# A change to a kernel

A Trainium2 kernel in Tile. Each change is traced through the code before it is run; then its result is given, and at the end why.

## The inputs

From the reference program:

~~~python
D_MODEL = 2048
BATCH = 1
SEQ = 256
DEPTH = 1
N_HEADS = 16
QK_NOPE_DIM = 128
ROPE_DIM = 64
V_HEAD_DIM = 128
Q_LORA_RANK = 512
KV_LORA_RANK = 512
MLA_WIDTH = N_HEADS * V_HEAD_DIM
CONV_WIDTH = D_MODEL
CONV_K = 3
ROPE_THETA = 10000.0
RMS_EPS = 1e-6
BLOCK_Q = 128
IN_SPLIT = [
    Q_LORA_RANK,
    KV_LORA_RANK,
    ROPE_DIM,
    MLA_WIDTH,
    CONV_WIDTH,
    CONV_WIDTH,
    CONV_WIDTH,
    CONV_WIDTH,
    D_MODEL,
    D_MODEL,
]
IN_TOTAL = sum(IN_SPLIT)
kernel_name = "hybrid_mla_shortconv_gated_merge"
_drawn_inputs = setup_inputs
def setup_inputs(seed: int = 0) -> dict:
    key = jax.random.key(seed)
    ks = jax.random.split(key, 16)
    f32 = jnp.float32
    def w(k, shape, fan_in):
        return jax.random.normal(k, shape, f32) * (fan_in ** -0.5)
    def gain(k, n):
        return 1.0 + 0.02 * jax.random.normal(k, (n,), f32)
    x = jax.random.normal(ks[0], (BATCH, SEQ, D_MODEL), f32)
    start = jax.random.randint(ks[1], (BATCH, 1), 0, 1024, dtype=jnp.int32)
    positions = start + jnp.arange(SEQ, dtype=jnp.int32)[None, :]
    return {
        "x": x,
        "positions": positions,
        "pre_norm_g": gain(ks[2], D_MODEL),
        "w_in": w(ks[3], (D_MODEL, IN_TOTAL), D_MODEL),
        "q_a_norm_g": gain(ks[4], Q_LORA_RANK),
        "w_q_b": w(ks[5], (Q_LORA_RANK, N_HEADS * (QK_NOPE_DIM + ROPE_DIM)), Q_LORA_RANK),
        "kv_a_norm_g": gain(ks[6], KV_LORA_RANK),
        "w_kv_b": w(ks[7], (KV_LORA_RANK, N_HEADS * (QK_NOPE_DIM + V_HEAD_DIM)), KV_LORA_RANK),
        "conv_w": w(ks[8], (CONV_K, CONV_WIDTH), CONV_K),
        "w_o_mla": w(ks[9], (MLA_WIDTH, D_MODEL), MLA_WIDTH),
        "w_o_conv": w(ks[10], (CONV_WIDTH, D_MODEL), CONV_WIDTH),
        "w_out": w(ks[11], (D_MODEL, D_MODEL), D_MODEL),
        "post_norm_g": gain(ks[12], D_MODEL),
    }
def setup_inputs(seed=0):
    import zlib
    import numpy as np
    out = dict(_drawn_inputs(seed))
    spreads = {}
    factors = {'q_a_norm_g': 8.0, 'kv_a_norm_g': 8.0, 'post_norm_g': 4.103}
    for name, (base, spread) in spreads.items():
        noise = np.random.default_rng([zlib.crc32(name.encode()), seed]).standard_normal(out[name].shape)
        drawn = base * np.exp(spread * noise) if base else spread * noise
        out[name] = __import__('jax').numpy.asarray(drawn.astype(out[name].dtype))
    for name, factor in factors.items():
        out[name] = (out[name] * factor).astype(out[name].dtype)
    return out
~~~

## The kernel

This version passes the check below. Parts that the changes do not touch are left out, as marked.

~~~python
import math
from contextlib import ExitStack
import numpy as np
import concourse.bass as bass
import concourse.tile as tile
from concourse import mybir
from concourse._compat import with_exitstack
from concourse.masks import make_causal_mask, make_identity
F32 = mybir.dt.float32
F32R = mybir.dt.float32r
I32 = mybir.dt.int32
AF = mybir.ActivationFunctionType
ALU = mybir.AluOpType
PSUM = bass.MemoryType.PSUM
P = 128
S = 256
NT = S // P
D = 2048
KD = D // P
H = 16
DN = 128
DR = 64
DV = 128
R = 512
KR = R // P
HG = 2
NG = H // HG
HV = 4
NV = H // HV
EPS = 1e-6
SCALE = 1.0 / math.sqrt(DN + DR)
MASKED = -3e38
UNIT = 2048
LINE = 32
HALF = UNIT // 2
SQ = S // 4
XW = S + R
PAIRS = KD // 2
FAST = (0, 3, 5, 7)
PV = {}
_at = 0
for _name, _n in (
    ("pre_g", KD), ("q_g", KR), ("kv_g", KR),
    ("freq", 1), ("sign", 1),
):
    PV[_name] = (_at, _n)
    _at += _n
PV_N = _at
def _two_pi():
    from fractions import Fraction
    return Fraction("6.28318530717958647692528676655900576839433879875021164195")
def _parts_exact(bits, n):
    from fractions import Fraction
    x = _two_pi()
    out = []
    for _ in range(n):
        e = math.frexp(float(x))[1]
        q = Fraction(2) ** (e - bits)
        c = (x / q).__floor__() * q
        out.append(float(c))
        x -= c
    return out
FINE = _parts_exact(9, 7)
COARSE = _parts_exact(16, 3)
_terms = [(2.0**29 * c, 0, c) for c in FINE] + [(2.0**14 * c, 1, c) for c in FINE]
TERMS = [(w, c) for m, w, c in sorted(_terms, reverse=True) if m > 2.0**-29]
@with_exitstack
def tile_layer(ctx: ExitStack, tc: tile.TileContext, xw, w0, xb, x, pos, pvec, post_g, wc, wz, wcv, wkr, wqk, wqr, wv, cwr, wd, wp, wo, out):
    nc = tc.nc
    def matmul(*a, **kw):
        return tc.keep_in_program_order(nc.tensor.matmul(*a, **kw))
    const = ctx.enter_context(tc.tile_pool(name="const", bufs=1))
    top = ctx.enter_context(tc.tile_pool(name="top", bufs=1, side="right"))
    ssq = top.tile([P, NT, LINE // 2], F32, name="ssq")
    part = top.tile([P, LINE], F32, name="part")[:, :NT]
    row_s = [top.tile([P, LINE], F32, name=f"fss{t}")[:, :1] for t in range(NT)]
    row_r = [top.tile([P, LINE], F32, name=f"frr{t}")[:, :1] for t in range(NT)]
    ident = top.tile([P, P], F32, name="ident")
    top.tile([P, 184 - P], F32, name="top_pad")
    wpool = ctx.enter_context(tc.tile_pool(name="wpool", bufs=1))
    psum = ctx.enter_context(tc.tile_pool(name="psum", bufs=1, space=PSUM))
    dram = ctx.enter_context(tc.tile_pool(name="dram", bufs=1, space=bass.MemoryType.DRAM))
    plan = []
    def add(ap, width=UNIT):
        plan.append((ap, width))
        return len(plan) - 1
    u_qa = [add(xw[i - 3] if i > 2 else None, 2 * XW) for i in range(KD // 2)]
    u_ckv = [add(wc[k]) for k in range(4)]
    u_kr = add(wkr, HALF)
    u_gate, u_head, u_grp = [[0] * 4 for _ in range(NV)], [[0] * 4 for _ in range(H)], {}
    made = {h: [] for h in range(H)}
    for h in range(H):
        g, second = divmod(h, HG)
        if g + 1 < NG:
            made[h].append(("a" if second else "r", g + 1))
    first = [("a", 0), ("r", 0), ("v", 0)]
    order = []
    for h in range(H):
        if h % HV == 0:
            order += [("z", 4 * (h // HV) + i) for i in range(3)]
            order += [("v", h // HV)] if h else []
            order += [("z", 4 * (h // HV) + 3)]
        order += (first if h == 0 else []) + [(h, 0), (h, 1), (h, 2)] + made[h] + [(h, 3)]
    for i, j in order:
        if i == "z":
            u_gate[j // 4][j % 4] = add(wz[j // 4, j % 4])
        elif i in ("a", "r", "v"):
            u_grp[i, j] = add({"a": wqk, "r": wqr, "v": wv}[i][j], R if i == "r" else UNIT)
        else:
            u_head[i][j] = add(wcv[i, j])
    pair_order = {(n, c): list(range(PAIRS)) for n in range(4) for c in range(2)}
    pair_order[0, 0] = [1, 2, 4, 0, 6, 3, 5, 7]
    for b in ((1, 0), (1, 1)):
        pair_order[b] = [0, 1, 3, 2, 5, 4, 7, 6]
    pair_order[2, 1] = [0, 1, 2, 4, 3, 6, 5, 7]
    pair_order[3, 0] = [0, 1, 3, 4, 2, 6, 5, 7]
    pair_order[3, 1] = [0, 1, 3, 4, 2, 6, 5, 7]
    fast = {(n, c): FAST[: {(0, 0): 2, (0, 1): 3}.get((n, c), 4)] for n in range(2) for c in range(2)}
    fast.update({(n, c): (4, 6) if n == 2 else (2, 5) for n in (2, 3) for c in range(2)})
    u_d, seven = {}, set()
    for n in range(4):
        for c in range(2):
            for k in pair_order[n, c]:
                u_d[n, c, k] = add(wd[n, c, k])
                if k in fast[n, c]:
                    seven.add(u_d[n, c, k])
    out_fast = (5, 7)
    u_pair, u_out = {}, {}
    for k in range(PAIRS):
        u_pair[k] = add(wp[k])
        if k == PAIRS // 2 - 1:
            u_out.update({(2, kk): add(wo[0, kk]) for kk in (0, 1)})
    seven.update(u_pair[k] for k in out_fast)
    u_out.update({(2, kk): add(wo[0, kk]) for kk in (2, 3)})
    u_out.update({(3, kk): add(wo[1, kk]) for kk in range(4)})
    raws, splits, early = {}, {}, {}
    done = {"raw": 0, "split": 0}
    def load_raw(i):
        ap, w = plan[i]
        t = early.get(i)
        if t is None:
            t = wpool.tile([P, UNIT], F32, name=f"raw{i}", tag="raw", bufs=3)
        if i == 0:
            pieces = [(S, XW, w0), (XW, 2 * XW, xb[0])]
        elif i in (1, 2):
            pieces = [(j * XW, (j + 1) * XW, xb[2 * i - 1 + j]) for j in range(2)]
        else:
            pieces = [(0, w, ap)]
        for a, b, piece in pieces:
            nc.sync.dma_start(out=t[:, a:b], in_=piece)
        raws[i] = t
        if i == u_qa[5]:
            tc.keep_in_program_order(nc.sync.dma_start(out=tables_pi, in_=pos))
        if i == u_ckv[1]:
            tc.keep_in_program_order(nc.sync.dma_start(out=x_tok, in_=x))
    def split_unit(i):
        t, w = raws.pop(i), plan[i][1]
        parts = []
        if i == u_kr:
            t = t[:, :w].rearrange("p (k c) -> p k c", k=KD)
            for h in range(2):
                both = wpool.tile([P, HALF], F32R, name=f"whi{i}_{h}", tag="whi", bufs=5)
                both = both[:, :].rearrange("p (k j c) -> p k j c", k=KD // 2, j=2)
                ks = slice(h * KD // 2, (h + 1) * KD // 2)
                split_act(both[:, :, 0], both[:, :, 1], t[:, ks])
                parts.append(both.rearrange("p k j c -> p k (j c)"))
            splits[i] = parts
            return
        if i <= u_qa[-1]:
            hi, lo = (wpool.tile([P, HALF], F32R, name=f"{o}{i}", tag=o, bufs=5) for o in ("whi", "wlo"))
            for j in range(2):
                k, o = 2 * i + j, j * XW
                src = x_first if k == 0 else t[:, o : o + S]
                split_scaled(x_both, src, k)
                split_act(hi[:, j * R : (j + 1) * R], lo[:, j * R : (j + 1) * R], t[:, o + S : o + XW], True)
            splits[i] = [(hi, lo)]
            return
        if i in seven:
            splits[i] = split_seven(i, t)
            return
        for h in range(0, w, HALF):
            n = min(HALF, w - h)
            if u_out[3, 0] <= i < u_out[3, 3]:
                pool = op if i == u_out[3, 0] else op_w
                hi, lo = (pool.tile([P, HALF], F32R, name=f"w{o}{i}_{h}") for o in ("hi", "lo"))
            else:
                hi = wpool.tile([P, HALF], F32R, name=f"whi{i}_{h}", tag="whi", bufs=5)
                lo = wpool.tile([P, HALF], F32R, name=f"wlo{i}_{h}", tag="wlo", bufs=5)
            split_act(hi[:, :n], lo[:, :n], t[:, h : h + n], i == u_head[0][1], i in (u_grp["r", 0], u_grp["v", 0], u_head[0][0]))
            parts.append((hi, lo))
        splits[i] = parts
    def split_seven(i, t):
        hi, lo = (wpool.tile([P, HALF], F32R, name=f"{o}{i}", tag=o, bufs=5) for o in ("whi", "wlo"))
        hi2, lo2 = part_hi(f"ph{i}"), part_lo(f"pl{i}")
        ta, tb = (sums(f"ts{i}_{j}") for j in range(2))
        ha, hb = (sums_hi(f"th{i}_{j}") for j in range(2))
        la, lb = (sums_lo(f"tl{i}_{j}") for j in range(2))
        plus = lambda o, a, b: nc.vector.tensor_tensor(o, a, b, op=ALU.add)
        two = lambda a: a.rearrange("p (j c) -> p j c", j=2)
        plus(two(ta[:, :]), two(t[:, :HALF]), t[:, 3 * R :].unsqueeze(1).to_broadcast([P, 2, R]))
        plus(tb[:, :R], ta[:, :R], t[:, R:HALF])
        plus(tb[:, R:], tb[:, :R], t[:, HALF : 3 * R])
# ... lines 203 to 205 left out
        split_act(hb[:, :], lb[:, :], tb[:, :])
        f = lambda a: (a[:, :R], a[:, R:])
        (b11, b22), (t1, t3), (t2, t4) = (list(zip(f(h), f(l))) for h, l in ((hi, lo), (ha, la), (hb, lb)))
        return {"b11": b11, "b22": b22, "b21": (hi2[:, :], lo2[:, :]), "t1": t1, "t2": t2, "t3": t3, "t4": t4}
    def ahead(i, raw=3, split=1):
        while done["raw"] < min(i + raw, len(plan)):
            load_raw(done["raw"])
            done["raw"] += 1
        while done["split"] < min(i + 1 + split, len(plan)):
            while done["raw"] <= done["split"]:
                load_raw(done["raw"])
                done["raw"] += 1
            split_unit(done["split"])
            done["split"] += 1
    def take(i):
        ahead(i)
        parts = splits.pop(i)
        if i in seven:
            return parts
        def piece(j, n):
            o = j * n
            h, o = o // HALF, o % HALF
            return parts[h][0][:, o : o + n], parts[h][1][:, o : o + n]
        return piece
    def bank(name, tag="mm", bufs=4):
        return psum.tile([P, 512], F32, name=name, tag=tag, bufs=bufs)
    def product(ps, a, b, first, last):
        (ah, al), (bh, bl) = a, b
        matmul(ps, ah, bh, start=first, stop=False)
        matmul(ps, ah, bl, start=False, stop=False)
        matmul(ps, al, bh, start=False, stop=last)
    def first_parts(blocks):
        for ps, w, both, first, _ in blocks:
            matmul(ps[:, :], w[0], both, start=first, stop=False)
    def second_parts(blocks):
        for ps, w, both, _, last in blocks:
            matmul(ps[:, :S], w[1], both[:, :S], start=False, stop=last)
    def split_act(hi, lo, src, keep=False, later=False):
        a = nc.scalar.activation(hi, src, AF.Copy)
        b = nc.vector.tensor_tensor(lo, src, hi.bitcast(F32), op=ALU.subtract)
        if keep:
            tc.keep_in_program_order(a)
        if keep or later:
            tc.keep_in_program_order(b)
    pv = const.tile([P, -(-PV_N // LINE) * LINE + S], F32, name="pv")
    nc.scalar.dma_start(out=pv[:, :], in_=pvec)
    x_first = pv[:, -(-PV_N // LINE) * LINE :]
    def col(name, k=0):
        o, _ = PV[name]
        return pv[:, o + k : o + k + 1]
    mhalf = const.tile([P, 1], F32, name="mhalf")
    nc.gpsimd.memset(mhalf[:, :], -0.5)
    hpi = const.tile([P, 1], F32, name="hpi")
    nc.gpsimd.memset(hpi[:, :], math.pi / 2)
    warm = const.tile([P, 1], F32, name="warm")
# ... lines 261 to 265 left out
    const.tile([P, LINE - 8 + 112], F32, name="const_pad")
    low = const.tile([P, HALF], F32, name="low", tag="low", bufs=1)
    cos_t, sin_t, r_x = (low[:, i * S : (i + 1) * S] for i in range(3))
    r_both = const.tile([P, LINE], F32, name="r_both")
    nc.gpsimd.memset(r_both[:, :], 0.0)
    r_col, r_sq = r_both[:, :NT], r_both[:, NT : 2 * NT]
    main = ctx.enter_context(ExitStack())
    hp = main.enter_context(tc.tile_pool(name="hp", bufs=1))
    x_both = hp.tile([P, KD, 2 * S], F32R, name="x_both")
    mix = {k: hp.tile([P, 2, 4 * P], F32R, name=f"mix{k}") for k in FAST[:2]}
    qa_parts = [hp.tile([P, 2, 2 * S], F32R, name=f"qa{i}", tag=f"qa{i}", bufs=1) for i in range(2)]
    cstack, astack = (main.enter_context(ExitStack()) for _ in range(2))
    cv_pool = cstack.enter_context(tc.tile_pool(name="cv_pool", bufs=1, side="right"))
    cv_f = cv_pool.tile([P, KD, S], F32, name="cv_f")
    at_pool = astack.enter_context(tc.tile_pool(name="at_pool", bufs=1, side="right"))
    at_f = at_pool.tile([P, H, S], F32, name="at_f")
    lstack, bstack = (main.enter_context(ExitStack()) for _ in range(2))
    lp = lstack.enter_context(tc.tile_pool(name="lp", bufs=1, side="right"))
    bp = bstack.enter_context(tc.tile_pool(name="bp", bufs=1, side="right"))
    ckv_both = bp.tile([P, KR, 2 * S], F32R, name="ckv")
    def qa(k):
        return qa_parts[k // 2][:, k % 2]
    def ckv(k):
        return ckv_both[:, k]
    kr = bp.tile([P, 2, S], F32R, name="kr")
    mask = bp.tile([P, 3 * P], F32, name="mask")
# ... lines 292 to 300 left out
    def temp(name, shape=(P, S), dt=F32, bufs=2, tag=None):
        tag, n = tag or name.rstrip("0123456789_"), shape[-1]
        if n % LINE == 0:
            return (lp if tag in ("cw", "mv1x", "mv2x") else bp).tile(list(shape), dt, name=name, tag=tag, bufs=bufs)
        return bp.tile([P, -(-n // LINE) * LINE], dt, name=name, tag=tag, bufs=bufs)[:, :n]
    def turned(src, via, n, far=None, queue=nc.gpsimd):
# ... lines 307 to 309 left out
        if far is None:
            far = dram.tile([P, P * n], F32, name="far", tag=f"far{n}", bufs=4)[:, :]
        def go():
            f = far.rearrange("(q y) (i m) -> i y q m", q=4, i=4)
            for i in range(4):
                m = via[32 * i : 32 * i + 32, :].rearrange("y (q m) -> y q m", q=4)
                tc.keep_in_program_order(queue.dma_start(out=f[i], in_=m))
        def come(dst):
            tc.keep_in_program_order(queue.dma_start(out=dst, in_=far))
        return go, come
    def by_rows(t, n):
        return t.rearrange("p (i k x) -> p k i x", i=4, k=n)
    def quarters(t):
        return t.rearrange("p k (i x) -> p k i x", i=4)
    def split_scaled(dst, src, k):
        if k < 2:
            a = nc.vector.tensor_scalar(dst[:, k, :S], src, col("pre_g", k), None, op0=ALU.mult)
        else:
            a = nc.scalar.activation(dst[:, k, :S], src, AF.Copy, scale=col("pre_g", k))
        tc.keep_in_program_order(a)
        tc.keep_in_program_order(
            nc.vector.scalar_tensor_tensor(
                dst[:, k, S:], src, col("pre_g", k), dst[:, k, :S].bitcast(F32), op0=ALU.mult, op1=ALU.subtract
            )
        )
    def squares(name, chunks):
        ss = temp(f"ss_{name}", (P, NT), tag="rms_s")
        for t, (src, junk) in enumerate(chunks):
            a = nc.scalar.activation(junk, src, AF.Square, accum_out=ss[:, t : t + 1])
            if name == "x":
                tc.keep_in_program_order(a)
        return ss
    def inverse_root(r, v):
        tc.keep_in_program_order(
            nc.gpsimd.tensor_tensor(r, v, mhalf[:, :].to_broadcast([P, NT]), op=ALU.pow)
        )
    def input_norm():
# ... lines 347 to 354 left out
        far = dram.tile([NT, S // NT], F32, name="far_r")
        rows_of = rt[:, :].rearrange("(q y) x -> y q x", q=4)
        for t in range(NT):
            tc.keep_in_program_order(
                nc.gpsimd.dma_start(out=far[t, :].rearrange("(q x) -> q x", q=4), in_=rows_of[t])
            )
        return lambda: tc.keep_in_program_order(
            nc.gpsimd.dma_start(out=r_x[:, :], in_=far[:, :].rearrange("t s -> (t s)").unsqueeze(0).to_broadcast([P, S]))
        )
    def whole(dst, ps):
        t = temp("half")
        nc.scalar.activation(t[:, :], ps[:, S:], AF.Copy)
        nc.vector.tensor_tensor(dst, ps[:, :S], t[:, :], op=ALU.add)
    def rows(dst):
        tc.keep_in_program_order(nc.vector.tensor_tensor(dst, dst, r_x[:, :], op=ALU.mult))
# ... lines 370 to 373 left out
        def scale(*a, **kw):
            tc.keep_in_program_order(nc.gpsimd.tensor_scalar(*a, **kw))
        def minus(*a):
            tc.keep_in_program_order(nc.gpsimd.tensor_tensor(*a, op=ALU.subtract))
        tc.keep_in_program_order(nc.gpsimd.tensor_copy(y[:, :], pi[:, :]))
        scale(r[:, :], y[:, :], col("freq"), None, op0=ALU.mult)
        def less(r, n, c):
            scale(y[:, :], n[:, :], c, None, op0=ALU.mult)
            minus(r[:, :], r[:, :], y[:, :])
# ... lines 383 to 411 left out
    def rope(src, dst, keep=False):
        a, b = temp("rp_a", bufs=1), temp("rp_b", bufs=1)
        first = nc.vector.tensor_tensor(a[:, :], src, cos_t[:, :], op=ALU.mult)
        if keep:
            tc.keep_in_program_order(first)
        for q in range(4):
            i, o = slice(32 * q, 32 * q + 32), slice(32 * (q ^ 1), 32 * (q ^ 1) + 32)
            nc.vector.tensor_tensor(b[o, :], src[i, :], sin_t[i, :], op=ALU.mult)
        nc.vector.tensor_tensor(dst, a[:, :], b[:, :], op=ALU.add)
    def latent_products(pss, k, w, wk):
        cols = [x_both[:, k, o : o + P] for o in (0, P, S, S + P)]
        wh, wl_ = w(wk, R)
        for i, ws, first, last in ((0, wh, True, False), (2, wh, False, False), (0, wl_, False, True)):
            for t in range(NT):
                matmul(
                    pss[t][:, :], cols[i + t], ws, start=first and k == 0, stop=last and k == KD - 1
                )
    def latent_norm(name, pss, then=None):
# ... lines 430 to 438 left out
        far = dram.tile([P, NT * R], F32, name=f"far_{name}")
        for t in range(NT):
            nc.scalar.activation(f[:, t, :], pss[t][:, :], AF.Copy, scale=r[:, t : t + 1])
            go, _ = turned(f[:, t, :], temp("cw", (P, 512), bufs=2), 4, far[:, t * R : (t + 1) * R], nc.sync)
            go()
        return lambda: tc.keep_in_program_order(
            nc.sync.dma_start(out=f, in_=far[:, :].rearrange("p (t c) -> p t c", t=NT))
        )
    def latent_split(name, both, g):
        f = lat_f[name].rearrange("p t (i k x) -> p k t i x", i=4, k=KR)
        for k in range(KR):
            hi, lo = (both(k)[:, o : o + S].rearrange("p (t i x) -> p t i x", t=NT, i=4) for o in (0, S))
            tc.keep_in_program_order(nc.scalar.activation(hi, f[:, k], AF.Copy, scale=col(g, k)))
            tc.keep_in_program_order(
                nc.vector.scalar_tensor_tensor(lo, f[:, k], col(g, k), hi.bitcast(F32), op0=ALU.mult, op1=ALU.subtract)
            )
# ... lines 455 to 474 left out
    ahead(u_kr)
    w = splits.pop(u_kr)
    ps = bank("kr")
    for k in range(KD):
# ... lines 479 to 485 left out
    def key_rope():
        rows(kr_f)
        rope(kr_f, kr_f, True)
        split_act(kr[:, 0, :], kr[:, 1, :], kr_f)
    def pair(name, shape, bufs=1):
        return [temp(f"{name}_{n}", shape, F32R, bufs, tag=f"{name}_{n}") for n in ("hi", "lo")]
# ... lines 492 to 499 left out
        def rest():
            second_parts(blocks)
            for ps in pss:
                f = temp("f")
                whole(f[:, :], ps)
                yield f
        return rest
    def group_a(g, together=False):
        w = take(u_grp["a", g])
        q = narrow([f"qn{g}_{j}" for j in range(HG)], w, 0, qa)
        keys = lambda: narrow([f"kn{g}_{j}" for j in range(HG)], w, HG, ckv)
        k = keys() if together else None
        yield
# ... lines 513 to 522 left out
    def group_r(g):
        kw = {} if g else {"tag": "cv", "bufs": 2}
        rest = narrow([f"qr{g}"], take(u_grp["r", g]), 0, qa, **kw)
        yield
        qr = temp("qr", (P, HG, S), F32R)
        (f,) = rest()
        rope(f[:, :], f[:, :])
        for j in range(HG):
            own, other = (slice(DR * i, DR * i + DR) for i in (j, 1 - j))
            split_act(qr[own, j, :], qr[other, j, :], f[own, :], g == 0)
        groups["r", g] = qr
    def group_v(v):
        vv = pair("vv", (P, NT, HV * DV))
        w = take(u_grp["v", v])
        for t in range(NT):
            ps = bank(f"vv{v}_{t}")
            for k in range(KR):
                c = [ckv(k)[:, o + t * P : o + (t + 1) * P] for o in (0, S)]
                product(ps[:, :], c, w(k, HV * DV), k == 0, k == KR - 1)
            split_act(vv[0][:, t, :], vv[1][:, t, :], ps[:, :], v == 0)
        groups["v", v] = vv
        yield
    def mixed(dst, blocks, raw):
        (a11, a21), (a12, a22) = blocks
        m7, m5, m6, m3 = (
            raw[:, j * P : (j + 1) * P].rearrange("p (i x) -> p i x", i=a11.shape[1]) if len(a11.shape) == 3 else raw[:, j * P : (j + 1) * P]
            for j in range(4)
        )
        minus = lambda o, a, b: nc.vector.tensor_tensor(o, a, b, op=ALU.subtract)
        minus(m7, a21, a11)
        minus(m5, a21, a22)
        minus(m6, a11, m5)
        minus(m3, a12, m6)
        split_act(dst[:, 0, :], dst[:, 1, :], raw)
    def mixed_x(dst, k, rows, raw):
        xs = [rows(j) for j in range(2)]
        for j, x in enumerate(xs):
            h, l = (x_both[:, 2 * k + j, o : o + S].bitcast(F32) for o in (0, S))
            nc.vector.tensor_tensor(x, h, l, op=ALU.add)
        mixed(dst, [[x[:, t * P : (t + 1) * P] for t in range(NT)] for x in xs], raw)
    def make(i, j, *more):
        return {"a": group_a, "r": group_r, "v": group_v}[i](j, *more)
    def finish_all(*steps):
        for g in steps:
            for _ in g:
                pass
    def scores(h):
# ... lines 570 to 580 left out
        for i in range(2):
            mm(o, qr[:, j, t1], kr[:, i, :], start=False, stop=i == 1)
        return lambda behind: softmax(h, sc, behind)
    def softmax(h, sc, behind):
        if h == 0:
# ... lines 586 to 611 left out
        go()
        return p, lambda: come(p[:, :])
    def turn(p):
        pt = temp("pt", (P, 2, 3 * P), F32R, 1)
        hi, lo = (pt[:, j : j + 1, :].rearrange("p o (k q) -> p (o k) q", k=3) for j in range(2))
        split_act(quarters(hi), quarters(lo), by_rows(p[:, :], 3), True)
        return pt
    def values(h, pt):
# ... lines 620 to 629 left out
        mm(both[:, :, P:], vv[0][:, 1, vs], pt[:, :, S:], start=False, stop=True)
        at = at_t[:, h // HV, :, :].rearrange("p t (i k x) -> p t i k x", i=4, k=HV)[:, :, :, j, :]
        f = temp("f")
        whole(f[:, :], o)
        nc.vector.tensor_tensor(at, f[:, :].rearrange("p (t i x) -> p t i x", t=NT, i=4), at, op=ALU.mult)
    at_t = at_f[:, :, :].rearrange("p (v t k) s -> p v t (k s)", v=NV, t=NT)
    z_ps = {}
    def quarter(pss, w, i):
        for t in range(NT):
            for k4 in range(4):
                k = 4 * i + k4
                a = [x_both[:, k, o + t * P : o + (t + 1) * P] for o in (0, S)]
                product(pss[t][:, :], a, w(k4, 512), k == 0, k == KD - 1)
    def gates(v, i):
        if i == 0:
            z_ps["now"] = [bank(f"z{v}_{t}") for t in range(NT)]
        quarter(z_ps["now"], take(u_gate[v][i]), i)
    def gates_done(v):
        for t in range(NT):
            ps, g, r = z_ps["now"][t], at_t[:, v, t, :], r_col[:, t : t + 1]
            nc.scalar.activation(g, ps[:, :], AF.Sigmoid, scale=r)
            now = nc.vector.scalar_tensor_tensor(g, ps[:, :], r, g, op0=ALU.mult, op1=ALU.mult)
            if v == 0:
                tc.keep_in_program_order(now)
    def gates_turn(v, t):
        g = at_t[:, v, t, :]
        go, come = turned(g, temp("cw", (P, 512), bufs=2), 4)
        go()
        return lambda: come(g)
    cv_t = cv_f[:, :, :].rearrange("p (j t k) s -> p j t (k s)", j=4, t=NT)
    cv_ps = {}
    def channels(h, i):
        if i == 0:
            cv_ps["now"] = [bank(f"cv{h}_{t}", tag="cv", bufs=2) for t in range(NT)]
        quarter(cv_ps["now"], take(u_head[h][i]), i)
        if i == 3:
            channels_done(*divmod(h, 4))
    def channels_done(j, n):
        for t in range(NT):
            ps, r = cv_ps["now"][t], r_col[:, t : t + 1]
            w, u = cv_w[:, t, :], cv_t[:, j, t, :]
            if n == 0:
                nc.scalar.activation(u, ps[:, :], AF.Copy, scale=r)
# ... lines 673 to 681 left out
    def channels_join(j, t):
        u, w = cv_t[:, j, t, :], cv_w[:, t, :]
        nc.vector.tensor_tensor(u, u, w, op=ALU.mult)
        via = temp("cw", (P, 512), bufs=2) if t else temp("mv2", (P, 512), bufs=1, tag="mv2x")
        go, come = turned(u, via, 4)
        go()
        return lambda: come(u)
    def taps(j, t):
        u, parts = cv_t[:, j, t, :], []
        def bring(dst, src):
            tc.keep_in_program_order(nc.gpsimd.dma_start(out=dst, in_=src))
        for d in (1, 2):
            m = temp(f"mv{d}", (P, 512), bufs=1, tag=f"mv{d}x")
            if t:
                bring(m[:d, :], cv_t[P - d :, j, 0, :])
            else:
                tc.keep_in_program_order(nc.gpsimd.memset(m[:d, :], 0.0))
            bring(m[d:, :], u[: P - d, :])
            parts.append(m[:, :])
        def tap(d):
            cw = temp("cw", (P, 512), bufs=2)
            bring(cw[:, :], cwr[2 - d : 3 - d, 512 * j : 512 * (j + 1)].to_broadcast([P, 512]))
            return cw
        def join(dst, a, b, op):
            tc.keep_in_program_order(nc.vector.tensor_tensor(dst, a, b, op=op))
        cws = [tap(d) for d in (1, 2)]
        yield
        for a, cw in zip(parts, cws):
            join(a, a, cw[:, :], ALU.mult)
        join(parts[0], parts[0], parts[1], ALU.add)
# ... lines 712 to 716 left out
    cv_w = bp.tile([P, NT, 512], F32, name="cv_w")
    tap, coming, ps_by_head = None, [], {}
    def arrive():
        coming.pop(0)()
    def score(h, later=False):
        made_here = scores(h)
        def rest():
            ps_by_head[h], come = made_here(later)
            coming.append(come)
        return rest if later else rest()
    for h in range(H):
        v, at = divmod(h, HV)
        if at == 0:
            for i in range(4):
                gates(v, i)
                if v == 0 and i == 0:
                    ckv_come()
                elif v == 0 and i == 1:
                    next(table_parts)
                    key_rope()
                elif v == 0 and i == 2:
                    latent_split("qa", qa, "q_g")
                elif v and i == 0:
                    arrive()
                elif v and i == 1:
                    pt = turn(ps_by_head.pop(h - 1))
                    next(tap)
                elif v and i == 2:
                    o = values(h - 1, pt)
                    next(o)
# ... lines 747 to 763 left out
        if h == 0:
            score(h)
        if at in (1, 3) and h < H - 1:
            arrive()
        if at == 0:
# ... lines 769 to 773 left out
        else:
            pt = turn(ps_by_head.pop(h - 1))
        if h == H - 2:
            score(h + 1)
        if h == 3 * HV + 1:
            mix[FAST[2]] = const.tile([P, 2, 4 * P], F32R, name=f"mix{FAST[2]}", tag="low", bufs=1)
        if v and at == 1:
            k = FAST[v - 1]
            mixed_x(mix[k], k, lambda j: temp("f")[:, :], temp("cw", (P, 512), bufs=2)[:, :])
        if h == H - 2:
            k = FAST[3]
            mix[k] = hp.tile([P, 2, 4 * P], F32R, name=f"mix{k}", tag="qa0", bufs=1)
            mixed_x(mix[k], k, lambda j: temp("f")[:, :], temp("cg", (P, 512), bufs=1)[:, :])
        if at == 2 or h == H - 1:
            next(tap)
# ... lines 789 to 796 left out
        if not at:
            arrive()
            if v:
                coming.append(channels_join(v - 1, 0))
        ahead_by_one = at in (0, 2) and h < H - 2
        if ahead_by_one:
            rest = score(h + 1, later=True)
        finish_all(*steps[::-1])
        if h == H - 1:
            pt = turn(ps_by_head.pop(h))
        channels(h, 3)
        if ahead_by_one:
            rest()
        if at == 2 or h == H - 1:
            next(tap)
        while len(coming) > ahead_by_one and h < H - 1:
            arrive()
        if h == H - 1:
# ... lines 815 to 817 left out
        if at == 1:
            tap = taps(v, 1)
            next(tap)
        elif at == 3 and h + 1 < H or h == H - 2:
            tap = taps(v, 0)
            next(tap)
    coming.append(channels_join(3, 0))
    while coming:
        arrive()
    bstack.close()
    spool = ctx.enter_context(ExitStack())
    sp = spool.enter_context(tc.tile_pool(name="sp", bufs=1))
    def ring(tag, dt, size=HALF, bufs=2):
        return lambda name: sp.tile([P, size], dt, name=name, tag=tag, bufs=bufs)
    sums, sums_hi, sums_lo = (ring(tag, dt) for tag, dt in (("ts", F32), ("th", F32R), ("tl", F32R)))
    for r in (sums, sums_hi):
        r("home")
    gate = [[None] * NT for _ in range(2)]
    def gate_tile(n, t):
        gate[n][t] = sp.tile([P, D], F32, name=f"g{n}_{t}")
# ... lines 838 to 843 left out
    def at_place(k):
        return x_both, k
    cv_first, cv_stack = {}, main.enter_context(ExitStack())
    def cv_place(k):
        return (cv_first["area"], k) if k < 8 else (x_both, k - 8)
    def m_place(k):
        return x_both, (k + 8) % KD
    def part_of(place):
        def part(k, t):
            area, k = place(k)
            return tuple(area[:, k, o + t * P : o + (t + 1) * P] for o in (0, S))
        return part
    x_part, cv_part, m_part = part_of(at_place), part_of(cv_place), part_of(m_place)
    def split_turned(src, place, c, t):
        area, k = place(4 * c)
        hi, lo = (area[:, k : k + 4, o + t * P : o + (t + 1) * P] for o in (0, S))
        split_act(quarters(hi), quarters(lo), by_rows(src, 4), True)
    def split_group(place, src, c):
        for t in range(NT):
            split_turned(src[:, c, t, :], place, c, t)
    def mixed_turned(dst, src, k):
        c, k = divmod(k, 2)
        rows = [by_rows(src(c, t), 4) for t in range(NT)]
        mixed(dst, [[x[:, 2 * k + j] for x in rows] for j in range(2)], const.tile([P, HALF], F32, name=f"xm{c}{k}", tag="low", bufs=1)[:, : 4 * P])
    def columns(c, j):
        return slice((2 * c + j) * R, (2 * c + j + 1) * R)
    def block(n, c, part, mix, between, outs=None):
        small = [("st", 1), ("o", 1), ("cv", 2), ("cv", 2)]
        homes = {False: [("mm", 4)] * 4, True: small}
        sums_at = n < 2 or c == 1
        q = {}
        for at, names in ((not sums_at, ("p2", "q3", "q4", "d22")), (sums_at, ("p1", "q5", "q7", "q6"))):
            for name, (tag, bufs) in zip(names, homes[at]):
                q[name] = bank(f"{name}_{n}{c}", tag=tag, bufs=bufs)
        order, quick = pair_order[n, c], fast[n, c]
        mix_part = lambda k, j: tuple(mix[k][:, o, j * P : (j + 1) * P] for o in range(2))
        calls = []
        for k in order:
            if k in quick:
                for name, a, b in (
                    ("p1", part(2 * k, 0), "b11"), ("q5", mix_part(k, 1), "t1"), ("q7", mix_part(k, 0), "t3"),
                    ("q6", mix_part(k, 2), "t2"), ("p2", part(2 * k + 1, 0), "b21"), ("q3", mix_part(k, 3), "b22"),
                    ("q4", part(2 * k + 1, 1), "t4"),
                ):
                    calls.append((k, name, a, b))
            else:
                for name, t, j in (("p2", 0, 0), ("q3", 0, 1), ("q4", 1, 0), ("d22", 1, 1)):
                    for i in range(2):
                        calls.append((k, name, part(2 * k + i, t), {(0, 0): 0, (1, 1): 1, (1, 0): 2, (0, 1): 3}[i, j]))
        firsts, lasts = {}, {}
        for at, (k, name, a, b) in enumerate(calls):
            firsts.setdefault(name, at)
            lasts[name] = at
        tt = lambda o, a, b, op=ALU.add: nc.vector.tensor_tensor(o, a, b, op=op)
        def first_sums(outs):
            ev = hp.tile([P, 2 * R], F32, name=f"ev_{n}{c}", tag="qa1", bufs=1)
            t_a, t_b = ev[:, :R], ev[:, R:]
            if outs is None:
                more = const.tile([P, HALF], F32, name=f"more_{n}{c}", tag="low", bufs=1)
                outs = [[t_a, t_b], [more[:, :R], more[:, R:]]]
            (o11, o12), (o21, o22) = outs
            nc.scalar.activation(t_a, q["p1"][:, :], AF.Copy)
            tt(t_b, q["q6"][:, :], t_a, ALU.subtract)
            tt(o21, q["q7"][:, :], t_b)
            tt(o12, q["q5"][:, :], t_b)
            tt(o22, q["q5"][:, :], o21)
            return outs, t_a
        at = 0
        for i, k in enumerate(order):
            w = take(u_d[n, c, k])
            if i == max(order.index(f) for f in quick) + 1:
                outs, t_a = first_sums(outs)
                (o11, o12), (o21, o22) = outs
            between(i)
            while at < len(calls) and calls[at][0] == k:
                _, name, a, b = calls[at]
                product(q[name][:, :], a, w[b] if k in quick else w(b, R), firsts[name] == at, lasts[name] == at)
                at += 1
        tt(o11, q["p2"][:, :], t_a)
        tt(o12, q["q3"][:, :], o12)
        tt(o21, q["q4"][:, :], o21, ALU.subtract)
        tt(o22, q["d22"][:, :], o22)
        return outs
    def features(c):
        for t in range(NT):
            split_turned(gate[0][t][:, c * R : (c + 1) * R], m_place, c, t)
    make_identity(nc, ident[:, :])
    for n in range(2):
        if n:
            lstack.close()
            last_gate = spool.enter_context(tc.tile_pool(name="last_gate", bufs=1))
            gate[1][1] = last_gate.tile([P, D], F32, name="g1_1")
        for c in range(2):
            def between(i):
                if n == c == 1 and i in (2, 4, 6):
                    split_group(at_place, at_t, i // 2 - 1)
            outs = [[gate[n][t][:, columns(c, j)] for j in range(2)] for t in range(NT)]
            block(n, c, x_part, mix, between, outs)
            for t in range(NT):
                for o in outs[t]:
                    nc.scalar.activation(o, o, AF.Sigmoid, scale=r_col[:, t : t + 1])
    def between(c, i):
        if c == 0 and i in (1, 2):
            if i == 1:
                split_group(at_place, at_t, 3)
            mixed_turned(mix_at[fast[2, 0][i - 1]], lambda c, t: at_t[:, c, t, :], fast[2, 0][i - 1])
        elif (c, i) == (0, 3):
            astack.close()
            cv_first["area"] = cv_stack.enter_context(tc.tile_pool(name="cv_first", bufs=1, side="right")).tile(
                [P, KD // 2, 2 * S], F32R, name="cv_first"
            )
        if (c, i) in ((0, 4), (0, 6), (1, 3), (1, 5)):
            split_group(cv_place, cv_t, {(0, 4): 0, (0, 6): 1, (1, 3): 2, (1, 5): 3}[c, i])
    quarters_of = [(t, j) for t in range(NT) for j in range(2)]
    mix_at = dict(zip(fast[2, 1], (mix[k] for k in FAST)))
    for c in range(2):
        q = block(2, c, x_part, mix_at, lambda i: between(c, i))
        for t, j in quarters_of:
            g = gate[0][t][:, columns(c, j)]
            nc.vector.tensor_tensor(g, q[t][j], g, op=ALU.mult)
    def between(c, i):
        if c == 0 and i in (1, 2):
            mixed_turned(mix_cv[fast[3, 0][i - 1]], lambda c, t: cv_t[:, c, t, :], fast[3, 0][i - 1])
        elif c and i in (4, 5):
            features(i - 4)
    mix_cv = dict(zip(fast[3, 0], (mix[k] for k in FAST)))
    for c in range(2):
        q = block(3, c, cv_part, mix_cv, lambda i: between(c, i))
        steps = []
        for t, j in quarters_of:
            m, y = (gate[i][t][:, columns(c, j)] for i in range(2))
            nc.vector.tensor_tensor(y, q[t][j], y, op=ALU.mult)
            nc.vector.tensor_tensor(m, m, y, op=ALU.add)
            steps.append((turned(m, y, 4), m))
            steps[-1][0][0]()
        for (_, come), m in steps:
            come(m)
    def out_product(ps, t, w, kk):
        for k4 in range(4):
            k = 4 * kk + k4
            product(ps[:, :], m_part(k, t), w(k4, 512), k == 0, k == KD - 1)
    def out_products(pss, w, kk):
        for t in range(NT):
            out_product(pss[t], t, w, kk)
    pair_banks = {
        tj: bank(f"pair{tj[0]}{tj[1]}", tag=tag, bufs=2 if tag == "cv" else 1)
        for tj, tag in zip(quarters_of, ("st", "o", "cv", "cv"))
    }
    block_of = {(0, 0): 0, (1, 1): 1, (1, 0): 2, (0, 1): 3}
    def pair_products(k):
        w = take(u_pair[k])
        for (t, j), ps in pair_banks.items():
            for i in range(2):
                product(ps[:, :], m_part(2 * k + i, t), w(block_of[i, j], R), k == i == 0, t == j == i == 1 and k == PAIRS - 2)
    mix_m = dict(zip(out_fast, (mix[k] for k in FAST)))
    def pair_by_seven(k, name, home):
        w = take(u_pair[k])
        part = lambda j: tuple(mix_m[k][:, o, j * P : (j + 1) * P] for o in range(2))
        last = k == out_fast[-1]
        ev, more = home
        t_a, t_b, o21, o22 = (e[:, o : o + R] for e in (ev, more) for o in (0, R))
        p1, q6 = (bank(f"{n}_{name}") for n in ("p1", "q6"))
        product(p1[:, :], m_part(2 * k, 0), w["b11"], True, True)
        product(q6[:, :], part(2), w["t2"], True, True)
        nc.scalar.activation(t_a, p1[:, :], AF.Copy)
        nc.vector.tensor_tensor(t_b, q6[:, :], t_a, op=ALU.subtract)
        product(pair_banks[0, 0][:, :], m_part(2 * k + 1, 0), w["b21"], False, last)
        product(pair_banks[0, 1][:, :], part(3), w["b22"], False, last)
        product(pair_banks[1, 0][:, :], m_part(2 * k + 1, 1), w["t4"], False, last)
        q5, q7 = (bank(f"{n}_{name}") for n in ("q5", "q7"))
        product(q5[:, :], part(1), w["t1"], True, True)
        product(q7[:, :], part(0), w["t3"], True, True)
        nc.vector.tensor_tensor(o21, q7[:, :], t_b, op=ALU.add)
        nc.vector.tensor_tensor(t_b, q5[:, :], t_b, op=ALU.add)
        nc.vector.tensor_tensor(o22, q5[:, :], o21, op=ALU.add)
    for k in range(PAIRS // 2):
        pair_products(k)
    pss = {2: [bank(f"out2_{t}") for t in range(NT)]}
    for kk in (0, 1):
        w = take(u_out[2, kk])
        if kk:
            for j in (2, 3):
                features(j)
                k = out_fast[j - 2]
                mixed_turned(mix_m[k], lambda c, t: gate[0][t][:, c * R : (c + 1) * R], k)
        out_products(pss[2], w, kk)
    held = [
        hp.tile([P, HALF], F32, name="ev_out", tag="qa1", bufs=1),
        const.tile([P, HALF], F32, name="more_out", tag="low", bufs=1),
    ]
    for k in range(PAIRS // 2, PAIRS):
        if k == out_fast[0]:
            pair_by_seven(k, "a", held)
        elif k in out_fast:
            home = [sums(f"held{i}") for i in range(2)]
            pair_by_seven(k, "b", home)
            for a, b in zip(held, home):
                nc.vector.tensor_tensor(a[:, :], a[:, :], b[:, :], op=ALU.add)
        else:
            pair_products(k)
    pair_out = dict(zip(quarters_of, (e[:, o : o + R] for e in held for o in (0, R))))
    for tj, o in pair_out.items():
        nc.vector.tensor_tensor(o, pair_banks[tj][:, :], o, op=ALU.subtract if tj == (1, 0) else ALU.add)
    spool.close()
    cv_stack.close()
    cstack.close()
    op_w = ctx.enter_context(tc.tile_pool(name="op_w", bufs=1, side="right"))
    op = ctx.enter_context(tc.tile_pool(name="op", bufs=1))
    xr = op.tile([P, NT, D], F32, name="xr")
    og = op.tile([P, NT, D], F32, name="og")
    gb = op.tile([P, D], F32, name="gb")
    nc.scalar.dma_start(out=gb[:, :], in_=post_g.to_broadcast([P, D]))
    nc.scalar.dma_start(out=xr[:, :, :], in_=x)
    def out_block(c, t, ps):
        cs = slice(512 * c, 512 * c + 512)
        junk = op.tile([P, 512], F32, name=f"junk{c}_{t}", tag="junk", bufs=2)
        nc.scalar.activation(junk[:, :], ps[:, :], AF.Square, accum_out=ssq[:, t, c : c + 1])
        if c == 3 and t:
            return ps
        og_now = nc.vector.tensor_tensor(og[:, t, cs], ps[:, :], gb[:, cs], op=ALU.mult)
        if c == 3:
            tc.keep_in_program_order(og_now)
    last = []
    def row_norm(t):
        ss, rr = row_s[t], row_r[t]
        nc.scalar.activation(ss[:, :], ssq[:, t, 3:4], AF.Sqrt, scale=1.0 / D, bias=part[:, t : t + 1])
        tc.keep_in_program_order(nc.vector.reciprocal(rr[:, :], ss[:, :]))
        return rr
    def normed(t, a, b, rr):
        cs = slice(a, b)
        r = nc.vector.scalar_tensor_tensor(
            og[:, t, cs], og[:, t, cs], rr[:, 0:1], xr[:, t, cs], op0=ALU.mult, op1=ALU.add
        )
        tc.keep_in_program_order(r)
    def store(t, a, b, src):
        tc.keep_in_program_order(nc.sync.dma_start(out=out[t * P : (t + 1) * P, a:b], in_=src))
    def finish(t):
        rr = row_norm(t)
        for a, b in ((0, 256), (256, 512), (512, 1024), (1024, 1536), (1536, 2048)):
            normed(t, a, b, rr)
            store(t, a, b, og[:, t, a:b])
    def finish_by_two(t, ps):
        fins = [bank(f"fin{i}", tag=tag, bufs=2 if tag == "cv" else 1)[:, :S] for i, tag in enumerate(("st", "o", "cv"))]
        cuts = [(512 + S * i, 512 + S * (i + 1)) for i in range(3)]
        for fin, (a, b) in zip(fins, cuts):
            matmul(fin, ident[:, :], xr[:, t, a:b], start=True, stop=False)
        def weighted(a, b):
            r = nc.vector.tensor_tensor(og[:, t, 1536 + a : 1536 + b], ps[:, a:b], gb[:, 1536 + a : 1536 + b], op=ALU.mult)
            tc.keep_in_program_order(r)
        weighted(0, 256)
        rr = row_norm(t)
        dg = op.tile([P, P], F32, name="dg")
        tc.keep_in_program_order(nc.scalar.activation(dg[:, :], ident[:, :], AF.Copy, scale=rr[:, 0:1]))
        o = op.tile([P, 768], F32, name="o_fin")
        for i, (fin, (a, b)) in enumerate(zip(fins, cuts)):
            matmul(fin, dg[:, :], og[:, t, a:b], start=False, stop=True)
            tc.keep_in_program_order(nc.scalar.activation(o[:, S * i : S * (i + 1)], fin, AF.Copy))
        normed(t, 0, 512, rr)
        store(t, 0, 512, og[:, t, :512])
        normed(t, 1280, 1536, rr)
        weighted(256, 512)
        store(t, 512, 1024, o[:, :512])
        normed(t, 1536, 2048, rr)
        store(t, 1280, 2048, og[:, t, 1280:])
        store(t, 1024, 1280, o[:, 512:])
    for kk in (2, 3):
        out_products(pss[2], take(u_out[2, kk]), kk)
    for (t, c), o in pair_out.items():
        out_block(c, t, o)
    for t in range(NT):
        out_block(2, t, pss[2][t])
    nc.vector.reduce_sum(part[:, :], ssq[:, :, :3], axis=mybir.AxisListType.X)
    nc.vector.tensor_scalar(part[:, :], part[:, :], 1.0 / D, EPS, op0=ALU.mult, op1=ALU.add)
    pss = [bank(f"out3_{t}") for t in range(NT)]
    for t in range(NT):
        for kk in range(4):
            if t == 0:
                last.append(take(u_out[3, kk]))
            out_product(pss[t], t, last[kk], kk)
        ps = out_block(3, t, pss[t])
        finish_by_two(t, ps) if t else finish(t)
def _cols(w):
    k, n = w.shape
    return np.ascontiguousarray(
        w.reshape(k // P, P, n // P, P).transpose(2, 1, 0, 3)
    ).reshape(n // P, P, k)
def _feat(v):
    return v.reshape(-1, P).T
def kernel(x, positions, pre_norm_g, w_in, q_a_norm_g, w_q_b, kv_a_norm_g, w_kv_b,
           conv_w, w_o_mla, w_o_conv, w_out, post_norm_g):
    import concourse.bacc as bacc
    from concourse.bass_utils import run_bass_kernel_spmd
    arr = lambda a: np.asarray(a)
    x, w_in, w_q_b, w_kv_b = arr(x), arr(w_in), arr(w_q_b), arr(w_kv_b)
    conv_w, w_o_mla, w_o_conv, w_out = arr(conv_w), arr(w_o_mla), arr(w_o_conv), arr(w_out)
# ... lines 1139 to 1141 left out
    q_a, c_kv, k_r, z, c_in, b_g, c_g, z_c, g_m, g_c = (
        w_in[:, a:b] for a, b in zip(cuts[:-1], cuts[1:])
    )
    wq = w_q_b.reshape(R, H, DN + DR)
    wkv = w_kv_b.reshape(R, H, DN + DV)
    def grouped(w):
        w = _cols(np.ascontiguousarray(w).reshape(R, -1)).reshape(NG, -1, P, R)
        return np.ascontiguousarray(w.transpose(0, 2, 1, 3)).reshape(NG, P, -1)
# ... lines 1150 to 1152 left out
    def in_pairs(w):
        q = w.reshape(PAIRS, 2, P, 2, 2, R).transpose(3, 0, 2, 1, 4, 5)
        return np.stack([q[..., i, j, :] for i, j in ((0, 0), (1, 1), (1, 0), (0, 1))], axis=-2).reshape(2, PAIRS, P, UNIT)
    freq = (10000.0 ** (-np.arange(0, DR, 2) / DR)).astype(np.float32)
    pv = np.zeros((P, PV_N), np.float32)
    cols = {
        "pre_g": _feat(arr(pre_norm_g)), "q_g": _feat(arr(q_a_norm_g)), "kv_g": _feat(arr(kv_a_norm_g)),
        "freq": np.tile(freq, 4)[:, None],
# ... lines 1161 to 1166 left out
    arrays = {
# ... lines 1168 to 1172 left out
        "pvec": np.concatenate([pv, np.zeros((P, -PV_N % LINE), np.float32), xt[0]], axis=1),
        "post_g": arr(post_norm_g).reshape(1, D),
        "wc": c_kv.reshape(4, 4, P, R).transpose(0, 2, 1, 3).reshape(4, P, UNIT),
        "wz": z.reshape(4, 4, P, 4, 512).transpose(3, 0, 2, 1, 4).reshape(4, 4, P, UNIT),
# ... lines 1177 to 1191 left out
    for name, a in arrays.items():
        ins[f"{name}_dram"] = a
        args.append(
            nc.dram_tensor(f"{name}_dram", a.shape, mybir.dt.from_np(a.dtype), kind="ExternalInput").ap()
        )
    args.append(nc.dram_tensor("out_dram", (S, D), F32, kind="ExternalOutput").ap())
# ... lines 1198 to 1202 left out
~~~

## The check

Each version is built for the chip and then run in the instruction-level simulator with its race detector on. The run must end, and the outputs must be finite and agree with the reference within bounds. A version can fail by a data race, a semaphore race, a deadlock, NaN or inf, wrong values, a read of memory that it has not written, or a refusal by the build. The simulator fills memory that was never written with NaN and refuses most reads of bytes that still belong to an earlier tile. Tile gives a tile its slot at its first write; tiles of one tag take their slots in the order in which the code first writes them, while other ready work may be reordered; a deadlock over slots is found when the kernel is built. The race detector takes semaphore waits and drains, with what follows from them, as order. Queue order serves between TensorE's matmuls and transposes, except in the row-tile case below; on another engine it does not order a compute instruction's write after an earlier compute instruction's read, whatever the distance. It also counts as data races, when nothing orders them, two engines on one PSUM bank and 32-partition quadrant, reads included; two matmuls from different row tiles of one tiling mode into one bank and quadrant; and two Pool instructions in which different Q7 cores both read or both write the same 16 partitions, the cores being counted from each operand's start partition. A wait on an engine's compute instruction covers its earlier compute instructions. Most reads of SBUF or PSUM bytes last written under another tensor's name are refused, padding included.

## Change 1, to the kernel above

~~~diff
--- before.py
+++ after.py
@@ -112,11 +112,10 @@
     pair_order[0, 0] = [1, 2, 4, 0, 6, 3, 5, 7]
     for b in ((1, 0), (1, 1)):
         pair_order[b] = [0, 1, 3, 2, 5, 4, 7, 6]
-    pair_order[2, 1] = [0, 1, 2, 4, 3, 6, 5, 7]
     pair_order[3, 0] = [0, 1, 3, 4, 2, 6, 5, 7]
     pair_order[3, 1] = [0, 1, 3, 4, 2, 6, 5, 7]
     fast = {(n, c): FAST[: {(0, 0): 2, (0, 1): 3}.get((n, c), 4)] for n in range(2) for c in range(2)}
-    fast.update({(n, c): (4, 6) if n == 2 else (2, 5) for n in (2, 3) for c in range(2)})
+    fast.update({(2, 0): (4, 6), (2, 1): (4, 6, 2), (3, 0): (2, 5), (3, 1): (2, 5)})
     u_d, seven = {}, set()
     for n in range(4):
         for c in range(2):
@@ -942,11 +941,18 @@
             for t in range(NT):
                 for o in outs[t]:
                     nc.scalar.activation(o, o, AF.Sigmoid, scale=r_col[:, t : t + 1])
+    later = []
+    def gated():
+        if later:
+            g, o = later.pop(0)
+            nc.vector.tensor_tensor(g, o, g, op=ALU.mult)
     def between(c, i):
+        gated()
         if c == 0 and i in (1, 2):
             if i == 1:
                 split_group(at_place, at_t, 3)
-            mixed_turned(mix_at[fast[2, 0][i - 1]], lambda c, t: at_t[:, c, t, :], fast[2, 0][i - 1])
+            for k in fast[2, 1][2 * i - 2 : 2 * i]:
+                mixed_turned(mix_at[k], lambda c, t: at_t[:, c, t, :], k)
         elif (c, i) == (0, 3):
             astack.close()
             cv_first["area"] = cv_stack.enter_context(tc.tile_pool(name="cv_first", bufs=1, side="right")).tile(
@@ -955,15 +961,15 @@
         if (c, i) in ((0, 4), (0, 6), (1, 3), (1, 5)):
             split_group(cv_place, cv_t, {(0, 4): 0, (0, 6): 1, (1, 3): 2, (1, 5): 3}[c, i])
     quarters_of = [(t, j) for t in range(NT) for j in range(2)]
-    mix_at = dict(zip(fast[2, 1], (mix[k] for k in FAST)))
+    mix_at = dict(zip(fast[2, 1], (mix[k] for k in FAST[:2])))
+    mix_at[fast[2, 1][2]] = hp.tile([P, 2, 4 * P], F32R, name="mix_at", tag="qa0", bufs=1)
     for c in range(2):
         q = block(2, c, x_part, mix_at, lambda i: between(c, i))
-        for t, j in quarters_of:
-            g = gate[0][t][:, columns(c, j)]
-            nc.vector.tensor_tensor(g, q[t][j], g, op=ALU.mult)
+        later += [(gate[0][t][:, columns(c, j)], q[t][j]) for t in (1, 0) for j in range(2)]
     def between(c, i):
-        if c == 0 and i in (1, 2):
-            mixed_turned(mix_cv[fast[3, 0][i - 1]], lambda c, t: cv_t[:, c, t, :], fast[3, 0][i - 1])
+        gated()
+        if c == 0 and i in (2, 3):
+            mixed_turned(mix_cv[fast[3, 0][i - 2]], lambda c, t: cv_t[:, c, t, :], fast[3, 0][i - 2])
         elif c and i in (4, 5):
             features(i - 4)
     mix_cv = dict(zip(fast[3, 0], (mix[k] for k in FAST)))
@@ -978,6 +984,13 @@
             steps[-1][0][0]()
         for (_, come), m in steps:
             come(m)
+    cv_stack.close()
+    cstack.close()
+    ends = ctx.enter_context(tc.tile_pool(name="ends", bufs=1, side="right"))
+    xr = ends.tile([P, NT, D], F32, name="xr")
+    gb = ends.tile([P, D], F32, name="gb")
+    nc.scalar.dma_start(out=gb[:, :], in_=post_g.to_broadcast([P, D]))
+    nc.scalar.dma_start(out=xr[:, :, :], in_=x)
     def out_product(ps, t, w, kk):
         for k4 in range(4):
             k = 4 * kk + k4
@@ -1045,15 +1058,9 @@
     for tj, o in pair_out.items():
         nc.vector.tensor_tensor(o, pair_banks[tj][:, :], o, op=ALU.subtract if tj == (1, 0) else ALU.add)
     spool.close()
-    cv_stack.close()
-    cstack.close()
     op_w = ctx.enter_context(tc.tile_pool(name="op_w", bufs=1, side="right"))
     op = ctx.enter_context(tc.tile_pool(name="op", bufs=1))
-    xr = op.tile([P, NT, D], F32, name="xr")
     og = op.tile([P, NT, D], F32, name="og")
-    gb = op.tile([P, D], F32, name="gb")
-    nc.scalar.dma_start(out=gb[:, :], in_=post_g.to_broadcast([P, D]))
-    nc.scalar.dma_start(out=xr[:, :, :], in_=x)
     def out_block(c, t, ps):
         cs = slice(512 * c, 512 * c + 512)
         junk = op.tile([P, 512], F32, name=f"junk{c}_{t}", tag="junk", bufs=2)
~~~

### Trace

1. The hunks, in order.
 - `pair_order[2, 1]` falls back to 0..7, and `fast[2, 1]` grows from (4, 6) to (4, 6, 2). This touches `u_d`, `seven` and the split rings.
 - `later` and `gated()` are added. The first `between` calls `gated()` and builds mixes for `fast[2, 1][2*i-2 : 2*i]`, using tag "low" and the mix tiles.
 - `mix_at` maps 4 and 6 to `mix[0]` and `mix[3]`, and maps 2 to a new hp tile of tag "qa0". The gate multiplies of blocks (2,0) and (2,1) go into `later`, t=1 first.
 - The second `between` calls `gated()`, and its mixes move from i=1,2 to i=2,3.
 - `cv_stack` and `cstack` close after block 3. A right-side pool `ends` holds `xr` and `gb`, and their DMAs are issued there instead of in `op`.

2. Weight units. `u_d[2,1,k]` is added in the order 0..7, and `block` iterates the same `pair_order`, so `take` sees rising indices. `seven` gains the unit of k=2. `split_seven` takes the four blocks of one UNIT, and `in_pairs` builds all `wd` units alike (b11, b22, b21, b12), whatever the method, so no host layout has to change. Lines 203 to 205 of `split_seven` are left out, and they serve every seven unit alike. Are the rings overrun? In (2,1) the sevens sit at positions 2, 4 and 6, each followed by an ordinary unit. In (1,0) they sit at 0, 2, 4 and 6, so the new spacing is no denser.

3. Accumulation in block (2,1), with `order` = 0..7 and `quick` = (4, 6, 2). `firsts["p1"]` falls at k=2 and `lasts["p1"]` at k=6; the same holds for q5, q7 and q6. `firsts["p2"]` falls at k=0 and `lasts["p2"]` at k=7. Each name has its own bank, so start=True clears only its own group. `first_sums` fires at max(4, 6, 2)+1 = 7, when all p1, q5, q6 and q7 products are issued. With c=1, `sums_at` is True, so p1.. use the st/o/cv banks. Those banks held p2, q3, q4 and d22 of (2,0), which the four closing `tt` calls of that block read. Those closing calls were not deferred; only the multiplies over SBUF were. The banks are free by then.

4. The new tile on tag "qa0", bufs=1. The earlier holders are `qa_parts[0]`, then `mix[7]` (`mix[k] = hp.tile(..., tag="qa0", bufs=1)` with k = FAST[3]). Is `mix[7]` still wanted afterwards? It is read in blocks (1,0) and (1,1) at k=7, last in (1,1). `mix_cv` zips (2, 5) with FAST and so takes `mix[0]` and `mix[3]`; `mix_m` zips (5, 7) the same way. Nobody reads `mix[7]` after (1,1). The first write of "mix_at" comes in (2,0) at i=2, after those matmuls in code. The shape [P, 2, 512] equals the old one. The slot release has no later holder to wait for.

5. Who writes each mix before its read? Block (2,0), i=1: the slice [0:2] gives 4 and 6. i=2: the slice [2:4] gives 2. (2,0) reads `mix_at[4]` at position 4 and `mix_at[6]` at 6; (2,1) reads `mix_at[2]` at position 2. Each mix is written whole by `split_act(dst[:, 0, :], dst[:, 1, :], raw)`, and the four subtractions m7, m5, m6, m3 fill all 512 columns of raw. Sources: k=2 gives c=1, k=0, so it reads `at_t[:, 1, t, :]`; k=6 reads c=3. Both lie in `at_f`, which is closed at (0,3), after i=2. The first write to `cv_first` comes at i=4 and has to wait for those readers, since Tile tracks the release.

6. Does the changed order of (2,1) break the x_both overwrites? `split_group(cv_place, cv_t, 2)` at (1,3) writes x_both 0..3, which pairs 0 and 1 read at positions 0 and 1. Group 3 at (1,5) writes x_both 4..7, which pairs 2 and 3 read at positions 2 and 3. Both are issued before. Pairs 4 to 7 read 8..15, which nothing overwrites until `features` in (3,1).

7. The deferred multiplies and the single-slot tags. After (2,0), `later` holds t=1 j0, t=1 j1, t=0 j0, t=0 j1. The t=1 operands live in `more_20` (tag "low"), the t=0 ones in `ev_20` (tag "qa1"). In (2,1) `gated()` pops one each at i=0, 1, 2, 3. `ev_21` and `more_21` are first written at i=7, after all four reads, and no `mixed_turned` runs at c=1. After (2,1) the same four are queued for (3,0). i=0 and i=1 pop both t=1 readers of `more_21`. At i=2 `gated()` runs first (t=0 j0, in `ev_21`), then `mixed_turned` writes xm10 into "low", which has no pending reader in later code. i=3 pops the last. `ev_30` comes at position index(5)+1 = 7. Could a "low" wait run in a circle? xm10, xm21 and `more_30` follow in code order, and each predecessor's readers stand ahead of the next first write, so no circle forms.

8. Are the gate values used too early? Columns of c=0 are multiplied in (2,1) and columns of c=1 in (3,0) by i=3. The first use, `tensor_tensor(m, m, y, ...)`, follows block (3,0) for c=0 and (3,1) for c=1. Eight are pushed and eight popped; none is dropped. `gated()` takes `o` and `g` from stored tuples, so late binding of `q` does no harm.

9. The later cv mixes. `order` for (3,0) is [0,1,3,4,2,6,5,7], so pair 2 is at position 4 and pair 5 at position 6. The writes at i=2 and i=3 precede both. They overwrite `mix[0]` and `mix[3]`, last read by (2,1) at pairs 4 and 6, a write after read that Tile orders by semaphore. `cv_t` stays allocated until after block 3.

10. The name xm10 now occurs twice (the at mix of k=2 and the cv mix of k=2). xm21 already occurred twice in the passing version (cv k=5 and m k=5), so a repeated name is no refusal.

11. `ends`. The right side holds top, cv_pool and cv_first at that point; `cv_stack` closes before `cstack`, last opened first. Freed: cv_first 8*512*4 = 16 KiB and cv_f 16 KiB. Taken: xr 16 KiB plus gb 8 KiB, 24 KiB in all, so the peak beside `sp` falls. Later `op` loses exactly these 24 KiB, so that total is unchanged. All reads of cv_f and cv_first (block 3 products, `mixed_turned` and `split_group` among them) are emitted earlier, and the two DMAs on the scalar queue wait for their release. Those reads depend on weight splits emitted before the DMAs, so ACT waits on nothing behind itself. Both tiles are written whole, under their own names, before `out_block` and the `ident` matmuls read them.

12. Legality and accuracy. `gated()` is a VectorE multiply of two SBUF operands from partition 0 with no PSUM side. One more pair by seven products in 2,1 adds rounding of the kind that blocks (1,0) and (1,1) already take on four pairs.

13. Weighing. No fault was found. The riskiest new access is the write of xm10 into "low" in (3,0) while `more_21` has deferred readers; `later += [... for t in (1, 0) ...]` closes it by popping both t=1 readers at i=0 and 1. The forecast is that this version passes.

Verdict before the run: it passes the check (chance of passing: 88 in 100).

### Result

The version passed the check.

## Why change 1 passed

A near version deadlocked:

~~~text
DeadlockException: Deadlock detected!
Tile xm20_7001 (needed by I-7002, InstTensorTensor from kernel.py::550) is waiting for a slot of tag 'low' of pool 'const' (bufs=1); all of that tag's slots are held by mix5_4982.
Tile th151_0_7168 (needed by I-7179, InstActivation from kernel.py::243) is waiting for a slot of tag 'th' of pool 'sp' (bufs=2); all of that tag's slots are held by th149_0_7081, th149_1_7082.
Tile whi152_1024_7213 (needed by I-7215, InstActivation from kernel.py::243) is waiting for a slot of tag 'whi' of pool 'wpool' (bufs=5); all of that tag's slots are held by whi149_7075, whi150_0_7127, whi150_1024_7131, whi151_7162, whi152_0_7209.
[cut]
~~~

From that version to this one (the hunks that bear on the fault; 2 others are left out):

~~~diff
--- before.py
+++ after.py
@@ -942,9 +942,16 @@
                 for o in outs[t]:
                     nc.scalar.activation(o, o, AF.Sigmoid, scale=r_col[:, t : t + 1])
+    later = []
+    def gated():
+        if later:
+            g, o = later.pop(0)
+            nc.vector.tensor_tensor(g, o, g, op=ALU.mult)
     def between(c, i):
+        gated()
         if c == 0 and i in (1, 2):
             if i == 1:
                 split_group(at_place, at_t, 3)
-            mixed_turned(mix_at[fast[2, 0][i - 1]], lambda c, t: at_t[:, c, t, :], fast[2, 0][i - 1])
+            for k in fast[2, 1][2 * i - 2 : 2 * i]:
+                mixed_turned(mix_at[k], lambda c, t: at_t[:, c, t, :], k)
         elif (c, i) == (0, 3):
             astack.close()
@@ -955,13 +962,13 @@
             split_group(cv_place, cv_t, {(0, 4): 0, (0, 6): 1, (1, 3): 2, (1, 5): 3}[c, i])
     quarters_of = [(t, j) for t in range(NT) for j in range(2)]
-    mix_at = dict(zip(fast[2, 1], (mix[k] for k in FAST)))
+    mix_at = dict(zip(fast[2, 1], (mix[k] for k in FAST[:2])))
+    mix_at[fast[2, 1][2]] = hp.tile([P, 2, 4 * P], F32R, name="mix_at", tag="qa0", bufs=1)
     for c in range(2):
         q = block(2, c, x_part, mix_at, lambda i: between(c, i))
-        for t, j in quarters_of:
-            g = gate[0][t][:, columns(c, j)]
-            nc.vector.tensor_tensor(g, q[t][j], g, op=ALU.mult)
+        later += [(gate[0][t][:, columns(c, j)], q[t][j]) for t in (1, 0) for j in range(2)]
     def between(c, i):
-        if c == 0 and i in (1, 2):
-            mixed_turned(mix_cv[fast[3, 0][i - 1]], lambda c, t: cv_t[:, c, t, :], fast[3, 0][i - 1])
+        gated()
+        if c == 0 and i in (2, 3):
+            mixed_turned(mix_cv[fast[3, 0][i - 2]], lambda c, t: cv_t[:, c, t, :], fast[3, 0][i - 2])
         elif c and i in (4, 5):
             features(i - 4)
~~~

The place most easily broken is tag "low", with `bufs=1`. `mix[FAST[2]] = const.tile(... tag="low", bufs=1)` puts `mix[5]` in that slot, and blocks (0,1), (1,0) and (1,1) read it. The `mixed_turned` calls of block (2,0) need the slot next: k=4 gives `xm20`.

The near version already had three fast pairs in (2,1), but kept `zip(fast[2, 1], (mix[k] for k in FAST))`. That sends 4 to `mix[0]`, 6 to `mix[3]` and 2 to `mix[5]`. So `mix[5]` gained a reader in (2,1), at pair 2. The matmuls are kept in program order. Pair 4 of (2,0) needs `mix[0]`, made from `xm20`, which needs the slot that is freed only after the later matmul. The message prints this head of the cycle: `xm20_7001` waits for 'low', held by `mix5_4982`. The waits on 'th' and 'whi' are likely its consequence, weight splits backing up.

Here `FAST[:2]` and `mix_at[fast[2, 1][2]] = hp.tile(... tag="qa0", bufs=1)` take pair 2 off `mix[5]`. Its last reader is then in (1,1), ahead of `xm20`. The loop over `fast[2, 1][2 * i - 2 : 2 * i]` writes the new tile; the near version wrote nothing for pair 2. The rule, from the code and the message: a single slot passes on only when every reader of its holder can finish first.

On a chip. No chip run of this version is shown, and a pass in the simulator leaves that open.

The trace in hindsight. The forecast was right. One clause of step 11 is false: the use beside `sp` falls after block 3, while its peak, reached by block 3, stays as it was. Recounted: eight multiplies pushed and popped, 16 + 16 KiB freed against 16 + 8 KiB taken, sevens at positions 2, 4, 6.

Steps 4 and 5 came nearest to deciding it: they put pair 2 in the "qa0" tile, whose former holder `mix[7]` has no reader after (1,1). The gap is in step 7. It asked for a circle on "low" but began with `xm10` of (3,0), leaving out `mix[5]`, the holder in front of `xm20`. Step 13 therefore named another access as the riskiest.

Step 2 rested partly on the omitted lines of `split_seven`. The pass settles its ring doubt, step 11's ACT order and step 12's accuracy in the simulator.

To carry over. When a change adds an entry to a table of reused tiles, find the tag and slot count behind each tile, and check that no single-slot tile gains a reader behind work that needs the slot's next holder.
